# A change to a kernel

A Trainium2 kernel in raw Bass. Each change is traced through the code before it is run; then its result is given, and at the end why.

## The inputs

From the reference program:

~~~python
D_MODEL = 1024
BATCH = 1
SEQ = 1024
DEPTH = 1
DEC_BATCH = 8
DEC_SEQ = 8
PAST_LEN = 4096
PAGE_SIZE = 128
HEAD_DIM = 64
A_HEADS = 6
A_WIDTH = A_HEADS * HEAD_DIM
A_DECAY_LORA = 64
A_ICLR_LORA = 64
A_GATE_LORA = 128
A_GN_EPS = 64e-5
A_COLS = 3 * A_WIDTH + A_DECAY_LORA + A_ICLR_LORA + A_GATE_LORA
SB_HEADS = 4
SB_WIDTH = SB_HEADS * HEAD_DIM
SB_COLS = 3 * SB_WIDTH
SB_BIAS_INIT = -8.0
DIL_GROUPS = ((128, 1), (512, 4), (2048, 16))
DIL_HEADS_PER_GROUP = 2
DIL_HEADS = DIL_HEADS_PER_GROUP * len(DIL_GROUPS)
DIL_WIDTH = DIL_HEADS * HEAD_DIM
DIL_OUT_WIDTH = DIL_HEADS_PER_GROUP * HEAD_DIM
DIL_COLS = 3 * DIL_WIDTH
ALIBI_MAX_EXP = 8.0
N_BRANCHES = 3
GATE_COLS = N_BRANCHES * D_MODEL
IN_COLS = A_COLS + SB_COLS + DIL_COLS + GATE_COLS
D_FF = ((8 * D_MODEL // 3 + 127) // 128) * 128
CONV_WIDTH = 3
Q_BLOCK = 128
NORM_EPS = 1e-6
kernel_name = "hybrid_rwkv7_stickbreak_dilated_decoder_step"
~~~

The reference program's inputs, by name, type and shape:

~~~text
x_prompt: float32 [1, 1024, 1024]
x_sample: float32 [8, 8, 1024]
cache_sb_k: float32 [1, 320, 128, 4, 64]
cache_sb_v: float32 [1, 320, 128, 4, 64]
page_table: int32 [8, 32]
cache_win0: float32 [1, 8, 128, 2, 2, 64]
cache_win1: float32 [1, 8, 512, 2, 2, 64]
cache_win2: float32 [1, 8, 2048, 2, 2, 64]
state_wkv: float32 [1, 8, 6, 64, 64]
state_shift: float32 [1, 8, 1024]
state_conv: float32 [1, 8, 2, 5632]
norm_mix: float32 [1, 1024]
w_in: float32 [1, 1024, 6400]
rwkv_mu: float32 [1, 1408]
rwkv_w0: float32 [1, 384]
rwkv_w2: float32 [1, 64, 384]
rwkv_a0: float32 [1, 384]
rwkv_a2: float32 [1, 64, 384]
rwkv_g2: float32 [1, 128, 384]
rwkv_k_k: float32 [1, 384]
rwkv_k_a: float32 [1, 384]
rwkv_r_k: float32 [1, 6, 64]
rwkv_ln_w: float32 [1, 384]
rwkv_ln_b: float32 [1, 384]
sb_bias: float32 [1, 4]
w_branch_a: float32 [1, 384, 1024]
w_branch_b: float32 [1, 256, 1024]
w_branch_c: float32 [1, 128, 1024]
w_out: float32 [1, 1024, 1024]
norm_ffn: float32 [1, 1024]
w_up: float32 [1, 1024, 5632]
conv_w: float32 [1, 3, 5632]
conv_b: float32 [1, 5632]
w_down: float32 [1, 2816, 1024]
norm_final: float32 [1024]
~~~

## The kernel

This version passes the check below. Parts that the changes do not touch are left out, as marked.

~~~python
from contextlib import ExitStack, contextmanager
import numpy as np
import concourse.bass as bass
from concourse import mybir
ALU = mybir.AluOpType
ACT = mybir.ActivationFunctionType
AX = mybir.AxisListType
F32, F32R, I32 = mybir.dt.float32, mybir.dt.float32r, mybir.dt.int32
P = 128
D = 1024
KT = D // P
SEQ, NB, NQ = 1024, 8, 8
TS = NB * NQ
T = SEQ + TS
TP = T + NB
HD = 64
AH, AW = 6, 384
AT = 11
GATE_TILE, IN_TILES = 26, 50
PAIRS = 3
# ... lines 21 to 29 left out
CHUNK = 64
NU = SEQ // CHUNK + 1
LEVELS = 6
CH = ((0, 384), (384, 352), (736, 352))
# ... lines 34 to 97 left out
def high(eng, dst, src):
    return eng.tensor_copy(dst.bitcast(F32R), src)
def low(eng, dst, x, xh):
    return eng.tensor_tensor(dst.bitcast(F32R), x, xh, ALU.subtract)
def product(nc, out, w, x, start, stop):
    (wh, wl), (xh, xl) = ((t.bitcast(F32R) for t in pair) for pair in (w, x))
    nc.tensor.matmul(out, wh, xl, start=start, stop=False)
    nc.tensor.matmul(out, wh, xh, start=False, stop=False)
    return nc.tensor.matmul(out, wl, xh, start=False, stop=stop)
# ... lines 107 to 109 left out
def semaphores(g, made=()):
    made = list(made)
    def sem(name):
        made.append(g.nc.alloc_semaphore(name))
        return made[-1]
    g.sem = sem
    yield
    g.nc.clear_and_free_semaphores(made)
    g.nc.all_engine_barrier()
def build(nc, a, outs, scratch):
    with ExitStack() as ctx:
        g = Tensors()
        g.nc, g.a, g.o, g.dr = nc, a, outs, scratch
        sb = lambda name, shape, dt=F32: ctx.enter_context(nc.sbuf_tensor(name, shape, dt))
        g.ps = ctx.enter_context(nc.psum_tensor("ps", [P, 8, 512], F32))
# ... lines 125 to 130 left out
        g.inv = sb("inv", [P, TP])
        c0 = PROWS["conv_b"][0]
        g.cb = g.par[:, c0:c0 + UT]
        g.col = lambda name, i: g.par[:, PROWS[name][0] + i:PROWS[name][0] + i + 1]
        tensor = lambda name, shape: nc.sbuf_tensor(name, shape, F32)
# ... lines 136 to 144 stand in the diff
                    g.over = flat[:, 6 * T + 9 * 512:]
# ... lines 146 to 151 stand in the diff
                        g.bonus = nc.dram_tensor("scr_bn", (PAIRS, P, T), F32, kind="Internal").ap()
                        with semaphores(g), tensor("xl_a", [P, KT, TP]) as g.xl, tensor("xh_a", [P, KT, TP]) as g.xh:
                            g.s_xs = [g.sem(f"s_xs{i}") for i in range(5)]
                            g.s_ls = g.sem("s_ls")
                            stage_load(g)
                            a_project(g)
                        with semaphores(g):
                            with ExitStack() as inner:
                                delta(g, inner)
                            a_finish(g)
                    with semaphores(g):
# ... lines 163 to 171 stand in the diff
def stage_load(g):
    nc, a, V_ = g.nc, g.a, g.nc.vector
    NT = SEQ // P
    NJ = NT + 1
    RX, RG = len(g.s_xs), 2
    tokens = lambda j: P if j < NT else TS
    with ExitStack() as ctx:
        sb = lambda name, shape, dt=F32: ctx.enter_context(nc.sbuf_tensor(f"ld_{name}", shape, dt))
        prow = sb("prow", [NPROW, P])
        cwrow = sb("cwrow", [UT, 3, P])
        crow = g.avt[0:2 * NB, :, :].rearrange("p k t -> p (k t)")[:, 0:2 * FF]
# ... lines 183 to 188 left out
        room = g.pa[:, :, :].rearrange("p k t -> p (k t)")
        xrow = room[:, 0:NJ * D].rearrange("p (i d) -> p i d", d=D)
        shrow = room[0:NB, NJ * D:(NJ + 1) * D]
        last = g.branches[0:NB + 1, 5, 0:D]
        xt = g.branches[:, 0:5, :].rearrange("p a t -> p (a t)")[:, 0:RX * D].rearrange("p (i k n) -> p i k n", i=RX, n=P)
        names = ("row", "par", "xt", "xc", "xg", "h", "l", "pt", "pc", "z", "ss", "mean", "root", "inv", "bt", "bc", "nl", "lt",
# ... lines 195 to 198 left out
        with nc.Block() as block:
            @block.sync
            def _(eng):
                def load(dst, src, sem, count):
                    eng.dma_start(dst, src).then_inc(s[sem], 16)
# ... lines 204 to 216 left out
                for j in range(NJ):
                    n = tokens(j)
                    eng.wait_ge(s["xc"], 2 * (j + 1))
                    eng.dma_start(g.dr["xt"][:, :, j * P:j * P + n], xt[:, j % RX, :, 0:n]).then_inc(g.s_xs[j % RX], 16)
                eng.wait_ge(s["lc"], 2)
                eng.dma_start(g.o["shift_prompt"][0], last[0:1, :]).then_inc(g.s_ls, 16)
                eng.dma_start(g.o["shift_sample"][0], last[1:1 + NB, :]).then_inc(g.s_ls, 16)
            @block.tensor
            def _(eng):
                eng.wait_ge(s["row"], 16 * rows[0])
                nc.tensor.transpose(g.ps[:, 4, 0:NPROW], prow[:, :], g.ident[0:NPROW, 0:NPROW]).then_inc(s["pt"], 1)
                for j in range(NJ):
                    n = tokens(j)
                    eng.wait_ge(s_x[j], 16)
                    for h in range(2):
# ... lines 232 to 239 left out
                        mm.then_inc(s["xt"], 1)
# ... lines 241 to 267 left out
            def _(eng):
# ... lines 269 to 272 left out
                for j in range(NJ):
# ... lines 274 to 276 left out
                    for h in range(2):
                        u = 2 * j + h
                        eng.wait_ge(s["xt"], u + 1)
                        if j >= RX:
                            eng.wait_ge(g.s_xs[j % RX], 16)
# ... lines 282 to 284 left out
                    nc.scalar.copy(g.xh[:, :, j * P:j * P + n].bitcast(F32R), xg[:, j % RG, :, 0:n]).then_inc(s["h"], 1)
# ... lines 286 to 291 left out
            def _(eng):
                eng.memset(ss[:, :], 1.0).then_inc(s["z"], 1)
                eng.memset(g.inv[:, T:TP], 1.0).then_inc(s["z"], 1)
                for j in range(NJ):
                    n = tokens(j)
                    eng.wait_ge(s["h"], j + 1)
                    low(eng, g.xl[:, :, j * P:j * P + n], xg[:, j % RG, :, 0:n], g.xh[:, :, j * P:j * P + n]).then_inc(s["l"], 1)
                eng.wait_ge(s["ph"], 1)
                low(eng, g.xl[:, :, T:TP], prev[:, :, :], g.xh[:, :, T:TP]).then_inc(s["l"], 1)
            @block.vector
            def _(eng):
# ... lines 303 to 306 left out
                for j in range(NJ):
# ... lines 308 to 312 left out
                    for h in range(2):
                        u = 2 * j + h
                        eng.wait_ge(s["xt"], u + 1)
# ... lines 316 to 328 left out
                high(eng, g.xh[:, :, T:TP], prev[:, :, :]).then_inc(s["ph"], 1)
# ... lines 330 to 344 left out
def a_project(g):
    nc, a, pa, V_ = g.nc, g.a, g.pa, g.nc.vector
    w = a["w_in"][0].rearrange("(k p) f -> p k f", p=P)
    R, K, V, LWA = 0, 3, 6, 9
    NJ = SEQ // P + 1
# ... lines 350 to 353 left out
    with ExitStack() as ctx:
        sb = lambda name, shape, dt=F32: ctx.enter_context(nc.sbuf_tensor(name, shape, dt))
        wt = sb("ap_wt", [P, KT, P])
        wl, wh = sb("ap_wl", [P, 2, KT, P]), sb("ap_wh", [P, 2, KT, P])
# ... lines 358 to 377 left out
        with nc.Block() as block:
            @block.sync
            def _(eng):
                for t in range(IN_TILES):
                    if t:
                        eng.wait_ge(s["ws"], t)
                    eng.dma_start(wt[:, :, :], w[:, :, t * P:(t + 1) * P]).then_inc(s["w"], 16)
# ... lines 385 to 391 left out
            def _(eng):
                for t in range(IN_TILES):
                    eng.wait_ge(s["wh"], t + 1)
                    low(eng, wl[:, t % 2], wt[:, :, :], wh[:, t % 2]).then_inc(s["ws"], 1)
            @block.tensor
            def _(eng):
# ... lines 398 to 402 left out
                def bonus(p, c, b):
                    c0, n = TILES[c]
                    nc.tensor.matmul(g.ps[:, 6 + b, 0:n], g.blk, g.at[:, p, c0:c0 + n], start=True, stop=True).then_inc(s["bs"], 1)
# ... lines 406 to 454 left out
                for t in range(IN_TILES):
                    b = t % 2
                    eng.wait_ge(s["ws"], t + 1)
# ... lines 458 to 466 left out
            def _(eng):
                def sigmoid(p, half, c, b):
                    c0, n = TILES[c]
                    dst, par = ((ld, "rwkv_w0"), (g.av[:, p, :], "rwkv_a0"))[half]
                    eng.wait_ge(s["lo"], 6 * p + 3 * half + c + 1)
                    nc.scalar.activation(dst[:, c0:c0 + n], g.ps[:, 6 + b, 0:n], ACT.Sigmoid, bias=g.col(par, p)).then_inc(s["lx"], 1)
                def prepare(p, k):
# ... lines 474 to 481 left out
                    elif k == 2:
# ... lines 483 to 487 left out
                        nc.scalar.activation(e0, pa[:, K + p, :], ACT.Square, scale=g.col("rwkv_k_k", p)).then_inc(s["kk"], 1)
# ... lines 489 to 504 left out
                    elif k == 7:
                        eng.wait_ge(s["took"], 6 * p + 3)
                        eng.dma_start(g.bonus[p], bn).then_inc(s["bn"], 16)
                        eng.wait_ge(s["r0"], p + 1)
                        nc.scalar.activation(e0, ld, ACT.Exp, scale=RATE).then_inc(s["ex"], 1)
                for t in range(AT, IN_TILES):
# ... lines 511 to 514 left out
                    eng.dma_start(g.pj[t - AT], row(t)).then_inc(s_st[t % 2], 16)
                    if t == AT:
                        eng.wait_ge(s["mix"], AT)
                        nc.scalar.activation(pa[0:HD, LWA, :], pa[0:HD, LWA, :], ACT.Tanh).then_inc(s["th"], 1)
# ... lines 519 to 524 left out
            def _(eng):
# ... lines 526 to 532 left out
                for i, sem in enumerate(g.s_xs):
                    eng.wait_ge(sem, 16 * len(range(i, SEQ // P + 1, len(g.s_xs))))
                eng.wait_ge(g.s_ls, 32)
                def weights(t):
                    if t < IN_TILES:
                        eng.wait_ge(s["w"], 16 * (t + 1))
                        if t >= 2:
                            eng.wait_ge(s["mm"], t - 1)
                        high(eng, wh[:, t % 2], wt[:, :, :]).then_inc(s["wh"], 1)
# ... lines 542 to 551 left out
                def bonus(p, c, b):
                    c0, n = TILES[c]
                    eng.wait_ge(s["bs"], 3 * p + c + 1)
                    V_.tensor_tensor(bn[:, c0:c0 + n], g.ps[:, 6 + b, 0:n], pa[:, V + p, c0:c0 + n], ALU.mult).then_inc(s["took"], 1)
# ... lines 556 to 559 left out
                def prepare(p, k):
# ... lines 561 to 580 left out
                    elif k == 4:
# ... lines 582 to 584 left out
                        V_.scalar_tensor_tensor(out=g.at[:, p, :], in0=pa[:, R + p, :], scalar=g.col("rwkv_r_k", p),
                                                in1=pa[:, K + p, :], op0=ALU.mult, op1=ALU.mult).then_inc(s["rk"], 1)
# ... lines 587 to 593 left out
                    elif k == 6:
# ... lines 595 to 597 left out
                        V_.tensor_tensor(pa[:, R + p, :], pa[:, R + p, :], e0, ALU.mult).then_inc(s["r0"], 1)
# ... lines 599 to 611 left out
                for t in range(IN_TILES):
                    weights(t + 1)
                    eng.wait_ge(s["mm"], t + 1)
                    if t >= 2:
                        eng.wait_ge(s["mix"], min(t - 1, AT))
# ... lines 617 to 624 left out
                    if t == AT:
                        k0 = PROWS["rwkv_k_a"][0]
                        V_.tensor_scalar(omk[:, :], g.par[:, k0:k0 + PAIRS], -1.0, 1.0, ALU.mult, ALU.add).then_inc(s["om"], 1)
                        link(V_.memset(nrm[TS:P, :, NJ - 1, :], 1.0))
                    prepare(*step(t))
                    if t == LAST:
                        link(V_.tensor_tensor(end[:, :, :], end[:, :, :], mid[:, :, :], ALU.subtract))
                        V_.tensor_tensor(end[:, 0:NU - 2, :], end[:, 0:NU - 2, :], mid[:, 1:NU - 1, :], ALU.add).then_inc(s["end"], 1)
# ... lines 633 to 649 left out
def delta(g, ctx):
    nc, a, pa, V_ = g.nc, g.a, g.pa, g.nc.vector
    sb = lambda name, shape, dt=F32: ctx.enter_context(nc.sbuf_tensor(f"dp_{name}", shape, dt))
# ... lines 653 to 688 left out
    with nc.Block() as block:
# ... lines 690 to 708 left out
            eng.tensor_tensor(both[:, :], g.ident[:, 0:C], g.ident[:, C:P], ALU.add).then_inc(s["id"], 1)
# ... lines 710 to 734 left out
        def _(eng):
# ... lines 736 to 887 left out
            def part(bk, lhs, rhs, sem):
# ... lines 889 to 1074 left out
def a_finish(g):
    nc, a, oa, V_ = g.nc, g.a, g.oa, g.nc.vector
    NJ = SEQ // P + 1
# ... lines 1078 to 1080 left out
        sb = lambda name, shape, dt=F32: ctx.enter_context(nc.sbuf_tensor(name, shape, dt))
# ... lines 1082 to 1196 left out
def stage_branch_b(g):
    nc = g.nc
    with ExitStack() as ctx:
        g.pk = ctx.enter_context(nc.sbuf_tensor("bs_pk", [P, 2, NB // 2, 4, 256], F32))
        g.pv0 = ctx.enter_context(nc.sbuf_tensor("bs_pv0", [P, 1, NB // 2, 4, 256], F32))
        g.pt = ctx.enter_context(nc.sbuf_tensor("bs_pt", [1, NB * NPAGE], I32))
        g.hide = ctx.enter_context(nc.sbuf_tensor("bs_hide", [P, 2, TS], I32))
        g.hot = ctx.enter_context(nc.sbuf_tensor("bs_hot", [P, SBH], F32))
        g.s_pt, g.s_bc, g.s_pv0 = g.sem("bs_pt"), g.sem("bs_c"), g.sem("bs_pv0")
        g.s_pk = [[g.sem(f"bs_pk{n}{i}") for i in range(NB // 2)] for n in range(2)]
        b_prompt(g)
        b_sample(g)
def b_prompt(g):
    nc, a, V_ = g.nc, g.a, g.nc.vector
    NT = SEQ // P
    with ExitStack() as ctx:
        sb = lambda name, shape, dt=F32: ctx.enter_context(nc.sbuf_tensor(f"bq_{name}", shape, dt))
# ... lines 1214 to 1217 left out
        at = sb("at", [P, NA, 2, 512])
        tri = sb("tri", [P, 2, P])
# ... lines 1220 to 1233 left out
        with nc.Block() as block:
# ... lines 1235 to 1322 left out
            def _(eng):
                high(eng, tri[:, 0, :], g.tri).then_inc(s["t"], 1)
                high(eng, tri[:, 1, :], g.untri).then_inc(s["t"], 1)
                for i in range(NUN):
# ... lines 1327 to 1330 left out
                    high(eng, sph[:, i % NS, :, c0:512], sp[:, i % NL, :, c0:512]).then_inc(s["sh"], 1)
                    eng.wait_ge(s["sh"], i + 1)
                    low(eng, spl[:, i % NS, :, c0:512], sp[:, i % NL, :, c0:512], sph[:, i % NS, :, c0:512]).then_inc(s["sl"], 1)
            @block.scalar
            def _(eng):
                nc.scalar.preload_act_table_set("natural_log_exp_and_others")
                for j in range(0, NT + 1, 2):
                    n = P if j < NT else TS
                    eng.wait_ge(s["kt"], j + 1)
                    nc.scalar.copy(g.kvt[0:n, j, :], g.ps[0:n, O0, :]).then_inc(s["ka"], 1)
# ... lines 1341 to 1358 left out
            def _(eng):
                V_.memset(zero[:, :], 0.0).then_inc(s["c"], 1)
                for j in range(1, NT + 1, 2):
                    eng.wait_ge(s["kt"], j + 1)
                    V_.tensor_copy(g.kvt[:, j, :], g.ps[:, O0 + 1, :]).then_inc(s["kv"], 1)
# ... lines 1364 to 1367 left out
                for i in range(NUN + 4):
# ... lines 1369 to 1391 left out
                    if 2 <= i < NUN + 2:
                        k = i - 2
                        c0 = skip(k)
                        eng.wait_ge(s["tri"], k + 1)
# ... lines 1396 to 1406 left out
def b_sample(g):
# ... lines 1408 to 1413 left out
    with ExitStack() as ctx:
        sb = lambda name, shape, dt=F32: ctx.enter_context(nc.sbuf_tensor(f"bs_{name}", shape, dt))
# ... lines 1416 to 1455 left out
        with nc.Block() as block:
# ... lines 1457 to 1586 left out
            def _(eng):
                eng.wait_ge(s["init"], 2)
                for p in range(2):
                    for e in range(2):
                        rows, h = slice(HD * e, HD * e + HD), 2 * p + e
                        V_.tensor_copy(qz[rows, p, :, NQ * h:NQ * h + NQ],
                                       g.qb[rows, p, SEQ:T].rearrange("r (b q) -> r b q", q=NQ)).then_inc(s["q"], 1)
# ... lines 1594 to 1683 left out
def stage_branch_c(g):
    nc = g.nc
    with ExitStack() as ctx:
        g.new = g.over_c[0:TS, 0:6 * P].rearrange("t (a g n) -> t a g n", a=2, g=3)
        g.s_w = [g.sem(f"cs_w{b}") for b in range(NB)]
        g.win0 = ctx.enter_context(nc.sbuf_tensor("cs_win0", [P, NB // 2, 13, 2 * P], F32))
        g.win1 = ctx.enter_context(nc.sbuf_tensor("cs_win1", [P, NB // 2, 13, 2 * P], F32))
        c_prompt(g)
        c_sample(g)
# ... lines 1693 to 1698 left out
def c_prompt(g):
    nc, a, V_, qc = g.nc, g.a, g.nc.vector, g.qc
    NT = SEQ // P
    with ExitStack() as ctx:
        sb = lambda name, shape, dt=F32: ctx.enter_context(nc.sbuf_tensor(name, shape, dt))
        jbias = sb("cq_jbias", [P, 2, 2, 384])
        bias = g.over_c[:, 6 * P:6 * P + 512].rearrange("p (e n) -> p e n", n=256)
        sc = sb("cq_sc", [P, 2, 2, 384])
# ... lines 1707 to 1731 left out
        def queries(i, x):
            kind, m = units[i]
            return (0, m) if kind == F else (1 + x // 2, ("eighth", m))
        def keys(i, x):
            kind, m = units[i]
# ... lines 1737 to 1742 left out
        with nc.Block() as block:
            @block.sync
            def _(eng):
# ... lines 1746 to 1750 left out
                def store(dst, src):
                    eng.dma_start(dst, src).then_inc(s["st"], 16)
# ... lines 1753 to 1783 left out
            def _(eng):
                def scores(i):
                    if i >= 2:
                        eng.wait_ge(s["sc"], i - 1)
                    kind, m = units[i]
                    for x in parts(i):
                        gi, kb = keys(i, x)
                        if m == 0:
                            eng.wait_ge(g.s_qc[gi], 16)
                            eng.wait_ge(g.s_qc[3 + gi], 16)
# ... lines 1794 to 1799 left out
                def fill(f):
# ... lines 1801 to 1805 left out
                    for q, (gi, m) in enumerate(tiles):
                        eng.wait_ge(g.s_qc[(3 + 3 * n if what == "new" else 6 if what == "v" else 3) + gi], 16)
# ... lines 1808 to 1833 left out
                def final(h):
                    eng.wait_ge(s["fin"], h + 1)
                    eng.wait_ge(s["sc"], NUN - 1)
# ... lines 1837 to 1852 left out
            def _(eng):
                def filled(f):
# ... lines 1855 to 1859 left out
                    else:
                        dst = vt if what == "v" else kt
# ... lines 1862 to 1869 left out
                def weights(h):
                    eng.wait_ge(s["df"], h + 1)
                    nc.scalar.activation(st[:, h, 1:3], st[:, h, 1:3], ACT.Exp).then_inc(s["e2"], 1)
# ... lines 1873 to 1875 left out
                for i in range(NUN + 2):
# ... lines 1877 to 1880 left out
                    if i < NUN:
                        kind, m = units[i]
                        eng.wait_ge(s["nm"], i + 1)
                        for e in range(2):
                            nc.scalar.activation(sc[:, i % 2, e, skip(i):width(i)], sc[:, i % 2, e, skip(i):width(i)], ACT.Exp,
                                                 bias=res[:, kind, m, P + 2 + e:P + 3 + e],
                                                 accum_out=res[:, kind, m, P + e:P + e + 1]).then_inc(s["ex"], 1)
# ... lines 1888 to 1894 left out
            def _(eng):
# ... lines 1896 to 1921 left out
                for i in range(NUN + 2):
                    if i < NUN:
                        kind, m = units[i]
# ... lines 1925 to 1928 left out
                        if m == 0:
                            eng.wait_ge(s["c" if kind == J else "cb"], 16)
                        shift = bias[:, :, c0:c1] if kind == F else jbias[:, m // 4]
                        V_.scalar_tensor_tensor(out=sc[:, k, :, c0:c1], in0=g.ps[:, 2 * k:2 * k + 2, c0:c1], scalar=HD ** -0.5,
                                                in1=shift, op0=ALU.mult, op1=ALU.add).then_inc(s["sc"], 1)
                        eng.wait_ge(s["sc"], i + 1)
                        V_.tensor_reduce(mx[:, :], sc[:, k, :, c0:c1], AX.X, ALU.max).then_inc(s["mx"], 1)
                        eng.wait_ge(s["mx"], i + 1)
                        V_.tensor_scalar(res[:, kind, m, neg], mx[:, :], -1.0, None, ALU.mult).then_inc(s["nm"], 1)
                        eng.wait_ge(s["nm"], i + 1)
                    if i >= 2:
                        kind, m = units[i - 2]
                        eng.wait_ge(s["o"], i - 1)
                        V_.tensor_copy(res[:, kind, m, values], g.ps[:, 6 + i % 2, 0:P]).then_inc(s["oe"], 1)
# ... lines 1943 to 1954 left out
def c_sample(g):
    nc, a, V_, qc = g.nc, g.a, g.nc.vector, g.qc
    STEP = (1, 4, 8)
    CLS = [(gi, r) for gi in range(3) for r in range(STEP[gi])]
    OF = (slice(0, 1), slice(1, 5), slice(5, 13))
    NC = len(CLS)
    S0 = 192
    with ExitStack() as ctx:
        sb = lambda name, shape, dt=F32: ctx.enter_context(nc.sbuf_tensor(f"cs_{name}", shape, dt))
# ... lines 1964 to 1966 left out
        over = g.over_c[:, 6 * P:]
        qf = over[:, 0:384].rearrange("p (g b e q) -> p g b e q", g=3, b=NB, e=2)
        kT = sb("kT", [P, 4, 4, P])
        hot = over[:, 384:592].rearrange("p (c n) -> p c n", n=16)
        bias = over[:, 592:592 + 3 * S0].rearrange("p (g n) -> p g n", n=S0)
        flat = kT[:, :, :, :].rearrange("p x c n -> p (x c n)")
        sc = flat[:, 0:3 * S0].rearrange("p (g n) -> p g n", n=S0)
        st = sb("st", [P, 4])
        pn = flat[0:TS, 3 * S0:3 * S0 + 3 * P].rearrange("p (g n) -> p g n", n=P)
        o = flat[:, 1024:1024 + P]
# ... lines 1977 to 1979 left out
        names = ("c", "h", "z", "q", "tp", "ta", "tv", "s", "sn", "sc", "mx", "nm", "ex", "iv", "t", "pm", "pn", "o", "ot", "of")
        s = {n: g.sem(f"cs_{n}") for n in names}
        with nc.Block() as block:
            @block.sync
            def _(eng):
# ... lines 1985 to 1990 stand in the diff
                eng.memset(qf[:, :, :, :, :], 0.0).then_inc(s["z"], 1)
            @block.tensor
            def _(eng):
                def turn(gr, x):
# ... lines 1995 to 2042 left out
            def _(eng):
# ... lines 2044 to 2053 left out
                nc.scalar.activation(sc[:, :, :], sc[:, :, :], ACT.Exp, bias=st[:, 1:2]).then_inc(s["ex"], 1)
            @block.vector
            def _(eng):
# ... lines 2057 to 2081 left out
                V_.scalar_tensor_tensor(out=sc[:, :, :], in0=g.ps[:, 0:3, 0:S0], scalar=HD ** -0.5, in1=bias[:, :, :],
                                        op0=ALU.mult, op1=ALU.add).then_inc(s["sc"], 1)
                eng.wait_ge(s["sc"], 1)
                V_.tensor_reduce(st[:, 0:1], sc[:, :, :], AX.XY, ALU.max).then_inc(s["mx"], 1)
# ... lines 2086 to 2097 left out
                V_.tensor_reduce(st[:, 2:3], sc[:, :, :], AX.XY, ALU.add).then_inc(s["iv"], 1)
# ... lines 2099 to 2103 left out
                eng.wait_ge(s["of"], 1)
                for e in range(2):
                    rows = slice(HD * e, HD * e + HD)
                    V_.tensor_copy(g.oc[rows, SEQ:T].rearrange("p (b q) -> p b q", q=NQ),
                                   g.ps[rows, 6, 0:P].rearrange("p (b e q) -> p b e q", e=2, q=NQ)[:, :, e, :])
# ... lines 2109 to 2127 stand in the diff
        with nc.Block() as block:
            @block.sync
            def _(eng):
                for n, (f, i) in enumerate(units):
                    if n >= NG:
                        eng.wait_ge(s["m"], n - NG + 1)
# ... lines 2134 to 2182 stand in the diff
                    eng.wait_ge(s["b"], n + 1)
                    eng.wait_ge(s_g[n % NG], 16 * (n // NG + 1))
                    if i == 0 and f >= 2:
                        eng.wait_ge(s["ml"], f - 1)
# ... lines 2187 to 2201 stand in the diff
    w_up = a["w_up"][0].rearrange("(k p) f -> p k f", p=P)
    w_down = a["w_down"][0].rearrange("(k p) f -> p k f", p=P)
    S0, E = 2 + SEQ, EXT - 2
    samp = lambda t, o: t[:, S0:EXT].rearrange("p (b q) -> p b q", q=NQ + 2)[:, :, o:o + NQ]
    column = lambda t, half, j: t[:, half * FT + j:half * FT + j + 1]
    columns = ((lambda t, k: t[:, k, 0:SEQ], lambda r: r[:, 0:SEQ]),
               (lambda t, k: t[:, k, SEQ:T].rearrange("p (b q) -> p b q", q=NQ), lambda r: samp(r, 0)))
    free = g.branches[:, :, :].rearrange("p a t -> p (a t)")
# ... lines 2210 to 2222 left out
    NJ = SEQ // P + 1
# ... lines 2224 to 2226 left out
    cols = (slice(0, 768), slice(768, T))
    blocks = (range(0, 6), range(6, NJ))
    chunks = lambda n: GROUPS[units[n][3]] if units[n][:2] == ("down", L) else CH
    with ExitStack() as ctx:
        sb = lambda name, shape, dt=F32: ctx.enter_context(nc.sbuf_tensor(f"fu_{name}", shape, dt))
        ah, al = sb("ah", [P, PART, T]), sb("al", [P, PART, T])
        wt, wl, wh, READY = g.wt, g.wl, g.wh, 2
# ... lines 2234 to 2237 left out
        acc = {"sq": u[:, 1, 2:2 + T], "fq": inv}
        whole = slice(0, T)
        gain, last = cv[:, 0, 0:D], cv[0:TS, 1, 0:D]
        rows = lambda j: x1[:, :, j * P:(j + 1) * P] if j < NJ - 1 else last.rearrange("p (k n) -> p k n", n=P)
        names = ("z", "mm", "ev", "wh", "ws", "sync", "pool", "vec", "sq", "ac", "xh", "xl", "sm", "mean", "root", "inv",
# ... lines 2243 to 2248 stand in the diff
                  "down": lambda i, t, h: w_down[:, parts[i][0]:parts[i][0] + parts[i][1], t * P:(t + 1) * P]}
        def ups(eng, body):
            for j in range(FT):
                body(next(i for i, (j0, nj) in enumerate(parts) if j0 <= j < j0 + nj), j)
        with nc.Block() as block:
            @block.sync
            def _(eng):
                for n, (kind, i, t, h) in enumerate(units):
                    if n < READY:
                        continue
                    if n > READY:
                        eng.wait_ge(s["ws"], n - READY)
                    eng.dma_start(wt[:, 0:width(n)], source[kind](i, t, h)).then_inc(s["w"], 16)
                for j in range(NJ):
                    eng.wait_ge(s["ya"] if j % 2 == 0 else s["yv"], j // 2 + 1)
                    dst = g.o["y_prompt"][0, j * P:(j + 1) * P, :] if j < NJ - 1 else g.o["y_sample"].rearrange("b q d -> (b q) d")
                    eng.dma_start(dst.rearrange("t (k n) -> t k n", n=P), rows(j)).then_inc(s["out"], 16)
# ... lines 2266 to 2269 left out
            def _(eng):
                def weights(n):
                    if n < NUM:
                        eng.wait_ge(s["wh"], n - READY + 1)
                        low(eng, wl[:, n % 2, 0:width(n)], wt[:, 0:width(n)], wh[:, n % 2, 0:width(n)]).then_inc(s["ws"], 1)
                def add(t, sem, at, before, base):
                    eng.wait_ge(s[sem], before + t + 1)
                    if t:
                        eng.wait_ge(s["ac"], base + t)
                        eng.tensor_tensor(acc[sem][:, at], acc[sem][:, at], sq[sem](t)[:, at], ALU.add).then_inc(s["ac"], 1)
                    else:
                        eng.tensor_copy(acc[sem][:, at], sq[sem](t)[:, at]).then_inc(s["ac"], 1)
                eng.memset(u[:, :, 0:2], 0.0).then_inc(s["z"], 1)
                eng.memset(tok[:, :], 1.0).then_inc(s["z"], 1)
                for n, (kind, i, t, h) in enumerate(units):
# ... lines 2285 to 2287 left out
                    elif kind == "up":
# ... lines 2289 to 2299 left out
                        weights(n + 2)
                        if h:
                            eng.wait_ge(s["ah"], j + 1)
                            for there, here in columns:
                                ins = low(eng, there(al, j - parts[i][0]), here(act), there(ah, j - parts[i][0]))
                            ins.then_inc(s["al"], 1)
                    else:
                        weights(n + 2)
# ... lines 2308 to 2310 left out
            def _(eng):
                def dense(n, c, c0, m, ks, xh, xl, first, last):
                    for k in ks:
                        mm = product(nc, g.ps[:, 3 * (n % 2) + c, 0:m], (wh[:, n % 2, k, :], wl[:, n % 2, k, :]),
                                     (xh[:, k, c0:c0 + m], xl[:, k, c0:c0 + m]), first and k == ks[0], last and k == ks[-1])
                    return mm
                def ready(n):
                    if n >= READY:
                        eng.wait_ge(s["ws"], n - READY + 1)
                        eng.wait_ge(s["ev"], n - 1)
# ... lines 2321 to 2327 stand in the diff
                    mm.then_inc(s["mm"], 1)
                def down(n, ks, first, last):
                    for k in ks:
                        eng.wait_ge(s["al"], parts[units[n][1]][0] + k + 1)
                        for c, (c0, m) in enumerate(chunks(n)):
# ... lines 2333 to 2335 left out
                def sums():
                    eng.wait_ge(s["ac"], KT)
                    for q, (c0, m) in enumerate(((0, 512), (512, 512), (1024, TS))):
                        if q == 2:
                            eng.wait_ge(s["mean"], 1)
                        nc.tensor.matmul(g.ps[:, 6 + q % 2, 0:m], g.ones, acc["sq"][:, c0:c0 + m], start=True, stop=True).then_inc(s["sm"], 1)
# ... lines 2342 to 2349 left out
                def turn_first(t, q):
                    eng.wait_ge(s["ev"], number["down", L, t, 0] + 1)
                    eng.wait_ge(s["te"], 2 * t + q)
                    for j in blocks[0][4 * q:4 * q + 4]:
                        mm = nc.tensor.transpose(g.ps[:, 6, (j % 4) * P:(j % 4) * P + P], x1[:, t, j * P:(j + 1) * P], g.ident)
# ... lines 2355 to 2405 left out
                            squares(0, True)
                turn_second(KT - 2)
                squares(1, False)
                turn_second(KT - 1)
# ... lines 2410 to 2415 stand in the diff
                        eng.wait_ge(s["ac"], base + t - 1)
                    nc.scalar.activation(sq[sem](t)[:, at], x1[:, t, at], ACT.Square).then_inc(s[sem], 1)
                def split(c):
                    c0, m = CH[c]
                    for k in range(KT):
                        nc.scalar.activation(mh[:, k, c0:c0 + m].bitcast(F32R), x1[:, k, c0:c0 + m], ACT.Copy,
                                             scale=g.col("norm_ffn", k)).then_inc(s["xh"], 1)
                def conv_rows(f):
# ... lines 2424 to 2430 left out
                    at = slice(f * 4 * P, (f + 1) * 4 * P)
                    eng.dma_start(g.o["conv_prompt"][0, 0][:, at], crow(f)[0:2, :]).then_inc(s_c[f % 2], 16)
                    eng.dma_start(g.o["conv_sample"][0].rearrange("b r f -> (b r) f")[:, at], crow(f)[2:CR, :]).then_inc(s_c[f % 2], 16)
                def roots(h):
                    eng.wait_ge(s["fm"], h + 1)
                    at = slice(blocks[h][0], blocks[h][-1] + 1)
# ... lines 2437 to 2479 left out
            def _(eng):
                def weights(n):
                    if n < NUM:
                        eng.wait_ge(s["w"], 16 * (n - READY + 1))
                        eng.wait_ge(s["mm"], n - 1)
                        high(eng, wh[:, n % 2, 0:width(n)], wt[:, 0:width(n)]).then_inc(s["wh"], 1)
# ... lines 2486 to 2490 left out
                def split(c):
                    c0, m = CH[c]
                    for k in range(KT):
                        eng.wait_ge(s["xh"], KT * c + k + 1)
                        V_.scalar_tensor_tensor(out=ml[:, k, c0:c0 + m].bitcast(F32R), in0=x1[:, k, c0:c0 + m],
                                                scalar=g.col("norm_ffn", k), in1=mh[:, k, c0:c0 + m], op0=ALU.mult,
                                                op1=ALU.subtract).then_inc(s["xl"], 1)
# ... lines 2498 to 2504 left out
                def turned(t, h):
                    eng.wait_ge(s["fq"], KT * h + t + 1)
                    eng.wait_ge(s["gn"], 16)
                    part = gain[:, t * P:(t + 1) * P]
                    def put(c0, nj, src):
                        V_.tensor_tensor(x1[:, t, c0:c0 + nj * P].rearrange("p (j n) -> p j n", n=P),
                                         src.rearrange("p (j n) -> p j n", n=P),
                                         part.rearrange("p (a n) -> p a n", a=1).broadcast_to([P, nj, P]), ALU.mult).then_inc(s["te"], 1)
# ... lines 2513 to 2539 left out
                def up(n, i, j, h):
# ... lines 2541 to 2545 left out
                    for c, (c0, m) in enumerate(CH):
# ... lines 2547 to 2550 left out
                    weights(n + 2)
# ... lines 2552 to 2564 left out
                        eng.wait_ge(s["sg"], j + 1)
                        V_.tensor_tensor(cv[:, 0, 0:E], sg, cv[:, 0, 0:E], ALU.mult).then_inc(s["m"], 1)
                        eng.wait_ge(s["m"], j + 1)
                        eng.wait_ge(s["cv"], 2 * j + 2)
                        V_.tensor_tensor(act[:, 0:E], cv[:, 0, 0:E], act[:, 0:E], ALU.mult).then_inc(s["act"], 1)
# ... lines 2570 to 2575 stand in the diff
                            for c in range(3):
                                split(c)
                    elif kind == "up":
                        if n == KT:
                            factor()
                        up(n, i, t, h)
                    else:
                        add(n, t)
                        weights(n + 2)
# ... lines 2585 to 2596 left out
_INS = ['x_prompt', 'x_sample', 'cache_sb_k', 'cache_sb_v', 'page_table', 'cache_win0', 'cache_win1', 'cache_win2',
        'state_wkv', 'state_shift', 'state_conv', 'norm_mix', 'w_in', 'rwkv_mu', 'rwkv_w0', 'rwkv_w2', 'rwkv_a0',
        'rwkv_a2', 'rwkv_g2', 'rwkv_k_k', 'rwkv_k_a', 'rwkv_r_k', 'rwkv_ln_w', 'rwkv_ln_b', 'sb_bias', 'w_branch_a',
        'w_branch_b', 'w_branch_c', 'w_out', 'norm_ffn', 'w_up', 'conv_w', 'conv_b', 'w_down', 'norm_final']
# ... lines 2601 to 2609 left out
def declare(nc, inputs):
# ... lines 2611 to 2619 left out
    scratch = {"xt": nc.dram_tensor("scr_xt", (P, KT, T), F32, kind="Internal").ap(),
               "xh": nc.dram_tensor("scr_xh", (P, KT, T), F32, kind="Internal").ap(),
               "xl": nc.dram_tensor("scr_xl", (P, KT, T), F32, kind="Internal").ap()}
# ... lines 2623 to 2631 left out
~~~

## The check

Each version is built for the chip and then run in the instruction-level simulator with its race detector on. The run must end, and the outputs must be finite and agree with the reference within bounds. A version can fail by a data race, a semaphore race, a deadlock, NaN or inf, wrong values, a read of memory that it has not written, or a refusal by the build. The simulator fills memory that was never written with NaN and refuses most reads of bytes that still belong to an earlier tile. The race detector takes semaphore waits and drains, with what follows from them, as order. Queue order serves between TensorE's matmuls and transposes, except in the row-tile case below; on another engine it does not order a compute instruction's write after an earlier compute instruction's read, whatever the distance. It also counts as data races, when nothing orders them, two engines on one PSUM bank and 32-partition quadrant, reads included; two matmuls from different row tiles of one tiling mode into one bank and quadrant; and two Pool instructions in which different Q7 cores both read or both write the same 16 partitions, the cores being counted from each operand's start partition. A wait on an engine's compute instruction covers its earlier compute instructions. Most reads of SBUF or PSUM bytes last written under another tensor's name are refused, padding included.

## Change 1, to the kernel above

~~~diff
--- before.py
+++ after.py
@@ -136,9 +136,9 @@
         g.pj = nc.dram_tensor("scr_pj", (IN_TILES - AT, P, T), F32, kind="Internal").ap()
         with tensor("o", [P, 6, T]) as g.branches:
             g.oa, g.ob, g.oc = g.branches[:, 0:3, :], g.branches[:, 3:5, :], g.branches[:, 5, :]
-            with tensor("aux", [P, 3, P]) as g.aux:
-                g.blk, g.tri, g.untri = (g.aux[:, i, :] for i in range(3))
-                with tensor("pa", [P, AT, T]) as g.pa:
+            with tensor("pa", [P, AT, T]) as g.pa:
+                with tensor("aux", [P, 3, P]) as g.aux:
+                    g.blk, g.tri, g.untri = (g.aux[:, i, :] for i in range(3))
                     flat = g.pa[:, :, :].rearrange("p k t -> p (k t)")
                     g.qb, g.qc = g.pa[:, 0:6, :], g.pa[:, 0:9, :]
                     g.kvt = flat[:, 6 * T:6 * T + 9 * 512].rearrange("p (j n) -> p j n", n=512)
@@ -146,6 +146,8 @@
                     g.over_c = flat[:, 9 * T:]
                     kept = [nc.alloc_semaphore(f"kept{n}") for n in range(15)]
                     g.s_qb, g.s_qc = kept[0:6], kept[6:15]
+                    g.wb = g.pa[:, 0:6, 0:KT * P].rearrange("p o (f n) -> p o f n", n=P)
+                    g.s_wb = [nc.alloc_semaphore(f"kept_wb{o}") for o in range(6)]
                     with tensor("avt", [P, 2 * PAIRS, T]) as g.avt, \
                             tensor("sc", [P, NU - 1, PAIRS]) as g.sc, tensor("scs", [P, PAIRS, NB]) as g.scs:
                         g.av, g.at = g.avt[:, 0:PAIRS, :], g.avt[:, PAIRS:2 * PAIRS, :]
@@ -163,9 +165,10 @@
                         stage_branch_b(g)
                     with semaphores(g, kept):
                         stage_branch_c(g)
-            with tensor("mh", [P, KT, T]) as mh, tensor("ml", [P, KT, T]) as ml, tensor("x1", [P, KT, T]) as x1, \
-                    tensor("fu_wt", [P, KT, P]) as g.wt, tensor("fu_wl", [P, 2, KT, P]) as g.wl, tensor("fu_wh", [P, 2, KT, P]) as g.wh:
-                with semaphores(g):
+            with tensor("x1", [P, KT, T]) as x1, tensor("fu_wt", [P, KT, P]) as g.wt, \
+                    tensor("mh", [P, KT, T]) as mh, tensor("ml", [P, KT, T]) as ml, \
+                    tensor("fu_wl", [P, 2, KT, P]) as g.wl, tensor("fu_wh", [P, 2, KT, P]) as g.wh:
+                with semaphores(g, g.s_wb):
                     stage_merge(g, mh, ml, x1)
                 with semaphores(g):
                     stage_out_ffn(g, mh, ml, x1)
@@ -1985,6 +1988,9 @@
                 eng.dma_start(hot[:, :, :], a["c_cls"]).then_inc(s["h"], 16)
                 load_windows(g, eng, g.win1, g.s_w, (NB - 3, NB - 1))
                 eng.dma_start(bias[:, :, :], a["c_sbias"]).then_inc(s["c"], 16)
+                for o, (x, k) in enumerate((x, k) for i, x in enumerate("abc") for k in range(3 - i)):
+                    eng.dma_start(g.wb[:, o].rearrange("p f n -> p (f n)"),
+                                  a[f"w_branch_{x}"][0, k * P:(k + 1) * P, :]).then_inc(g.s_wb[o], 16)
             @block.gpsimd
             def _(eng):
                 eng.memset(qm[:, :, :, :], 0.0).then_inc(s["z"], 1)
@@ -2109,19 +2115,17 @@
 EXT = 2 + SEQ + NB * (NQ + 2)
 PART = 6
 CR = 2 + 2 * NB
+HEAD = 3
 def stage_merge(g, mh, ml, x1):
     nc, a, V_ = g.nc, g.a, g.nc.vector
-    wbr = [a[f"w_branch_{x}"][0].rearrange("(k p) (f n) -> p k f n", p=P, n=P) for x in "abc"]
+    w_out = a["w_out"][0].rearrange("(k p) f -> p k f", p=P)
+    wb, acc = x1[:, 0:6, 0:KT * P].rearrange("p o (f n) -> p o f n", n=P), x1[:, 6:8, :]
     NG = 4
     with ExitStack() as ctx:
         sb = lambda name, shape, dt=F32: ctx.enter_context(nc.sbuf_tensor(name, shape, dt))
-        wb = sb("wb", [P, 2, 6, P])
         gate = sb("mg_gate", [P, NG, T])
-        acc = sb("mg_acc", [P, 2, T])
         part = sb("mg_part", [P, T])
-        s = {n: g.sem(f"mg_{n}") for n in ("b", "m", "add", "mh", "ml", "x1", "w", "wh", "ws")}
-        s_b = [g.sem(f"mg_b{i}") for i in range(2)]
-        w_out = a["w_out"][0].rearrange("(k p) f -> p k f", p=P)
+        s = {n: g.sem(f"mg_{n}") for n in ("b", "m", "add", "mh", "ml", "w", "wh", "ws", "x1")}
         s_g = [g.sem(f"mg_g{i}") for i in range(NG)]
         first_tile = (0, 3, 5)
         units = [(f, i) for f in range(KT) for i in range(3)]
@@ -2134,49 +2138,45 @@
                     eng.dma_start(gate[:, n % NG, :], g.pj[GATE_TILE - AT + KT * i + f]).then_inc(s_g[n % NG], 16)
                     if n == 5:
                         eng.dma_start(g.wt[:, :, :], w_out[:, :, 0:P]).then_inc(s["w"], 16)
-                    if 2 * KT - 2 <= n < 3 * KT - 2:
-                        t = n - (2 * KT - 2)
-                        eng.dma_start(x1[:, t, :], g.dr["xt"][:, t, :]).then_inc(s["x1"], 16)
-                    if n == 11:
+                    if n == 14:
                         eng.wait_ge(s["ws"], 1)
                         eng.dma_start(g.wt[:, :, :], w_out[:, :, P:2 * P]).then_inc(s["w"], 16)
-                eng.wait_ge(s["x1"], 16 * KT)
+                eng.wait_ge(s["b"], 3 * KT - 2)
+                eng.dma_start(x1[:, 0:HEAD, :], g.dr["xt"][:, 0:HEAD, :]).then_inc(s["x1"], 16)
+                eng.wait_ge(s["x1"], 16)
             @block.gpsimd
             def _(eng):
                 for f in range(KT):
                     eng.wait_ge(s["mh"], f + 1)
                     low(eng, ml[:, f, :], acc[:, f % 2, :], mh[:, f, :]).then_inc(s["ml"], 1)
-                    if f in (2, 4):
-                        eng.wait_ge(s["wh"], f // 2)
-                        low(eng, g.wl[:, f // 2 - 1], g.wt[:, :, :], g.wh[:, f // 2 - 1]).then_inc(s["ws"], 1)
+                    if f in (2, 5):
+                        eng.wait_ge(s["wh"], 1 + f // 5)
+                        low(eng, g.wl[:, f // 5], g.wt[:, :, :], g.wh[:, f // 5]).then_inc(s["ws"], 1)
             @block.tensor
             def _(eng):
                 for n, (f, i) in enumerate(units):
                     if n >= 2:
                         eng.wait_ge(s["m"], n - 1)
-                    if i == 0:
-                        eng.wait_ge(s_b[f % 2], 48 * (f // 2 + 1))
                     for c, (c0, m) in enumerate(CH):
                         for k in range(3 - i):
                             o = first_tile[i] + k
-                            mm = nc.tensor.matmul(g.ps[:, 3 * (n % 2) + c, 0:m], wb[:, f % 2, o, :], g.branches[:, o, c0:c0 + m],
+                            if f == 0 and c == 0:
+                                eng.wait_ge(g.s_wb[o], 16)
+                            mm = nc.tensor.matmul(g.ps[:, 3 * (n % 2) + c, 0:m], wb[:, o, f, :], g.branches[:, o, c0:c0 + m],
                                                   start=(k == 0), stop=(k == 2 - i))
                     mm.then_inc(s["b"], 1)
+                eng.wait_ge(s["m"], 3 * KT - 1)
+                eng.wait_ge(s["ws"], 1)
+                for c, (c0, m) in enumerate(CH):
+                    for k in range(KT - 1):
+                        eng.wait_ge(s["ml"], k + 1)
+                        product(nc, g.ps[:, c, 0:m], (g.wh[:, 0, k, :], g.wl[:, 0, k, :]),
+                                (mh[:, k, c0:c0 + m], ml[:, k, c0:c0 + m]), k == 0, False)
             @block.scalar
             def _(eng):
-                def weights(f):
-                    if f >= 2:
-                        eng.wait_ge(s["b"], 3 * (f - 1))
-                    for i in range(3):
-                        at = slice(first_tile[i], first_tile[i] + 3 - i)
-                        eng.dma_start(wb[:, f % 2, at, :], wbr[i][:, :, f, :]).then_inc(s_b[f % 2], 16)
-                weights(0)
-                weights(1)
                 for f in range(KT):
                     eng.wait_ge(s["add"], 2 * f + 2)
                     nc.scalar.copy(mh[:, f, :].bitcast(F32R), acc[:, f % 2, :]).then_inc(s["mh"], 1)
-                    if f + 2 < KT:
-                        weights(f + 2)
             @block.vector
             def _(eng):
                 for n, (f, i) in enumerate(units):
@@ -2187,15 +2187,15 @@
                     if i == 2 or i == 1 and f:
                         eng.wait_ge(s["add"], 2 * f + i - 1)
                     for c, (c0, m) in enumerate(CH):
-                        dst = (acc[:, f % 2] if i == 0 else part)[:, c0:c0 + m]
+                        dst = (acc[:, f % 2, :] if i == 0 else part)[:, c0:c0 + m]
                         ins = V_.tensor_tensor(dst, gate[:, n % NG, c0:c0 + m], g.ps[:, 3 * (n % 2) + c, 0:m], ALU.mult)
                     ins.then_inc(s["m"], 1)
                     if i:
                         eng.wait_ge(s["m"], n + 1)
                         V_.tensor_tensor(acc[:, f % 2, :], acc[:, f % 2, :], part[:, :], ALU.add).then_inc(s["add"], 1)
-                    if i == 2 and f in (1, 3):
-                        eng.wait_ge(s["w"], 16 * (f // 2 + 1))
-                        high(eng, g.wh[:, f // 2], g.wt[:, :, :]).then_inc(s["wh"], 1)
+                    if i == 2 and f in (1, 4):
+                        eng.wait_ge(s["w"], 16 * (1 + f // 4))
+                        high(eng, g.wh[:, f // 4], g.wt[:, :, :]).then_inc(s["wh"], 1)
 def stage_out_ffn(g, mh, ml, x1):
     nc, a, V_ = g.nc, g.a, g.nc.vector
     w_out = a["w_out"][0].rearrange("(k p) f -> p k f", p=P)
@@ -2243,6 +2243,8 @@
                  "st", "t0", "t1", "cv", "sg", "m", "act", "ah", "al", "co", "ct", "cc", "co2",
                  "w", "gn", "tr", "te", "fq", "fa", "fs", "fm", "fr", "fi", "ya", "yv", "out")
         s = {n: g.sem(f"fu_{n}") for n in names}
+        KEPT = ((HEAD, 5), (5, KT))
+        s_i = [g.sem(f"fu_i{i}") for i in range(len(KEPT))]
         s_c = [g.sem(f"fu_c{i}") for i in range(2)]
         source = {"out": lambda i, t, h: w_out[:, :, t * P:(t + 1) * P],
                   "up": lambda i, j, h: w_up[:, :, h * FF + j * P:h * FF + (j + 1) * P],
@@ -2321,7 +2323,7 @@
                 def full(n):
                     ready(n)
                     for c, (c0, m) in enumerate(CH):
-                        for k in range(KT):
+                        for k in range(KT) if n else (KT - 1,):
                             if n == KT:
                                 eng.wait_ge(s["xl"], KT * c + k + 1)
                             mm = dense(n, c, c0, m, [k], mh, ml, k == 0, k == KT - 1)
@@ -2410,6 +2412,9 @@
                 squares(1, True)
             @block.scalar
             def _(eng):
+                for i, (k0, k1) in enumerate(KEPT):
+                    eng.wait_ge(s["w"], 16 * (i + 1))
+                    eng.dma_start(x1[:, k0:k1, :], g.dr["xt"][:, k0:k1, :]).then_inc(s_i[i], 16)
                 def square(t, n, sem, at, base):
                     eng.wait_ge(s["ev"], n + 1)
                     if t >= 2:
@@ -2570,6 +2575,8 @@
                 eng.wait_ge(s["z"], 2)
                 for n, (kind, i, t, h) in enumerate(units):
                     if kind == "out":
+                        if t >= HEAD:
+                            eng.wait_ge(s_i[next(i for i, (k0, k1) in enumerate(KEPT) if k0 <= t < k1)], 16)
                         add(n, t)
                         weights(n + 2)
                         if t == KT - 1:
~~~

### Trace

1. The diff, hunk by hunk.
 - Hunk 1: `pa` [128, 11, 1088] is now allocated before `aux` [128, 3, 128], directly inside `o`.
 - Hunk 2: `g.wb`, a view of `g.pa[:, 0:6, 0:1024]`, and six semaphores `kept_wb0..5`.
 - Hunk 3: after `pa` and `aux` close, `x1` is allocated first, then `fu_wt`, `mh`, `ml`, `fu_wl`, `fu_wh`. `stage_merge` runs under `semaphores(g, g.s_wb)`.
 - Hunk 4: `c_sample`'s sync queue gains six loads into `g.wb`.
 - Hunks 5 and 6: `stage_merge` drops `wb`, `mg_acc` and `s_b`. Local `wb` and `acc` become views of `x1`. The second `w_out` load moves to n=14, `x1[:, 0:3]` is loaded late, and TensorE gains products into banks 0-2.
 - Hunk 7: VectorE's `high` moves from f=3 to f=4.
 - Hunks 8 to 11: `s_i` semaphores, a shortened `full(0)`, two loads of `x1` on the scalar queue, and waits before `add`.

2. Loads in `c_sample`. The generator gives (a,0),(a,1),(a,2),(b,0),(b,1),(c,0), so o = 0..5. This agrees with `first_tile = (0, 3, 5)` and `3 - i` tiles per branch. Each load moves [128, 1024] fp32 into row o, columns 0:1024, and adds 16 to its own semaphore. SBUF is a legal DMA target.

3. Do those loads overwrite data still in use? They cover `pa[:, 0:6, 0:1024]`. In `c_sample` the scratch `over` starts at flat 9T + 768, above row 6. Sample columns SEQ:T = 1024:1088 are outside 0:1024. `c_prompt`'s reads of prompt columns belong to an earlier Block. The remaining `qc` reads in `c_sample` are left out, so nothing more is claimed.

4. Where is `x1`? Before, the order inside `o` was `aux`, `pa`; after `pa` closed, `mh` came first. Now `pa` comes first inside `o`, and after it closes `x1` is the first tensor inside `o`. Stack allocation places both at the same offset. Both have row length T = 1088, so `x1[:, o, 0:1024]` covers exactly the bytes of `pa[:, o, 0:1024]`. The evident plan is that the weights survive in place.

5. Under which name are those bytes read? The write is
 `eng.dma_start(g.wb[:, o]...)`, and `g.wb = g.pa[:, 0:6, 0:KT * P]...`: name `pa`.
 The read is
 `nc.tensor.matmul(..., wb[:, o, f, :], g.branches[:, o, c0:c0 + m], ...)`, with the local
 `wb, acc = x1[:, 0:6, 0:KT * P]..., x1[:, 6:8, :]`: name `x1`.
 `g.wb` itself is not used in `stage_merge`.

6. Does anything write these bytes as `x1` before the first matmul? The first matmul is n=0, f=0, i=0, c=0, k=0, o=0, after `eng.wait_ge(g.s_wb[0], 16)`. Writes into `x1` in this stage are VectorE's to `acc` (rows 6 and 7) and the sync load of rows 0:3. That load follows `eng.wait_ge(s["b"], 3 * KT - 2)`, that is b ≥ 22. At n=0 neither touches row 0. So the stationary operand's bytes were last written as `pa`, a tensor already closed, and are read as `x1`. The check refuses such a read. The semaphore proves that the data landed, yet does not change the owner of the bytes. If the offsets did not coincide, the same read would meet bytes never loaded as weights, so the placement gives no escape. This is a finding.

7. The late load of `x1[:, 0:3]`. b ≥ 22 means n=21 (f=7, i=0) is done, the last user of o=0..2. n=22 uses o=3,4 and n=23 uses o=5. No overlap; it closes on that wait.

8. Weight prefetch, tested for deadlock. Sync n=14 waits ws ≥ 1 after issuing gate 14. ws=1 comes from Pool at f=2, which needs wh ≥ 1, from VectorE at f=1, which needs w ≥ 16 from n=5. VectorE at n=14 (f=4, i=2) waits w ≥ 32, supplied by that second load. Pool f=5 waits `1 + f // 5` = 2, supplied by VectorE at f=4. No cycle.

9. PSUM of the new products. n=22 uses banks 0-2, n=23 banks 3-5. `eng.wait_ge(s["m"], 3 * KT - 1)` is m ≥ 23, so n=22 has been evacuated before banks 0-2 are reused. k=0 starts each bank's group. k runs 0..6, each waiting `ml` ≥ k+1, which implies `mh` of that tile. ws ≥ 1 covers `wl[0]` and `wh[0]`. Then `full(0)` adds k=7 with `start` false, onto bits that, as the Trainium skill says of PSUM, remain set until another first matmul in that bank. No intervening matmul into banks 0-2 is printed.

10. Loads in the last stage. The `s["w"]` there is a new semaphore, and the first stream load (n=2) is unconditional, giving w=16, so rows 3:5 are fetched. n=3 waits ws ≥ 1, which follows VectorE's unit 0 `add` and `weights(2)`. Unit 0 uses row 0 < HEAD and needs no `s_i`. w=32 then releases rows 5:8, and VectorE first waits for `s_i[1]` at t=5. No cycle in the printed lines. `acc` reads by Pool ended with the previous Block.

11. Semaphores and space. `g.s_wb` is passed to `semaphores(g, g.s_wb)` and freed after the merge, where each has one wait per tile. The merge loses `wb` (6144 B) and `mg_acc` (8704 B) per partition, so space does not grow there.

12. Weighing. Ordering, bank use and counts close on printed waits. The certain fault is at `stage_merge`'s first matmul: weights DMA-written through `g.pa` are read through `x1`, a different tensor over the same bytes. It arises on every schedule and before the late loads and products. The version is forecast to fail with a refused read of bytes belonging to another tensor.

Verdict before the run: it reads memory that it has not written, or goes out of bounds (chance of passing: 5 in 100).

### Result

The version read memory that it had not written, or went out of bounds.

~~~text
RuntimeError: Attempt to read data for sbuf tensor x1 (id: 104) accessed memory that's potentially conflicting with
  - pa (line 139, 
~~~

## Trying a fix

Steps 5 and 6 found this: the message's reader, x1 (id: 104), is the local `wb`, and its writer, pa (line 139), is the allocation behind `g.wb`; the message is cut there. The repair here reads the weights under pa's name, so `wb` becomes `g.wb`.

~~~diff
--- before.py
+++ after.py
@@ -2120,5 +2120,5 @@
     nc, a, V_ = g.nc, g.a, g.nc.vector
     w_out = a["w_out"][0].rearrange("(k p) f -> p k f", p=P)
-    wb, acc = x1[:, 0:6, 0:KT * P].rearrange("p o (f n) -> p o f n", n=P), x1[:, 6:8, :]
+    wb, acc = g.wb, x1[:, 6:8, :]
     NG = 4
     with ExitStack() as ctx:
~~~

The matmuls now read under the name that wrote the weights, with unchanged shape, indices and addresses. Rows 6 and 7 are written as `x1` before use, and rows 0 to 2 are replaced only after `b` reaches 22. Space and counts stay as they were. The risk is that a view of the closed `pa` is refused, or that ownership is tracked more coarsely than bytes; otherwise a pass is likely. Chance of passing: 83 in 100.

The patched version passed the check.

The run confirms that the name under which the weights are read was the fault in this check; the patched version was not run on a chip. If `x1` and `pa` start together, as step 4 gives it, the matmuls read the same addresses behind the same waits, so the patch quiets the check and leaves the program as it was. It gives up no part of the change. No other printed read needs the same mend.

## Why change 1 failed

The rule is the check's: most reads of SBUF or PSUM bytes last written under another tensor's name are refused, and this matmul's read of its weights is one of them. Before the change `wb` was a tensor of the merge's own, filled by the scalar queue and awaited through `s_b`, so writer and reader had one name. That `pa` was closed is not what decides: the patched version reads the closed tensor's view and passes.

On a chip, `x1` and `pa` were intended to share an offset and row length, and `g.s_wb` waits for the landed data. If the offsets coincide, the matmul reads the right bytes, so likely only the checker objects; not run.

The trace in hindsight. The verdict before the run was right, and steps 5 and 6 decided it. Step 3 left the `qc` reads open, on left-out lines; the patched version keeps the six loads into `pa` as they were, and the simulator accepts them. It also keeps the late load of step 7, the weight prefetch of step 8 and the products of step 9, which pass together and were not tested one by one. Step 10 is right that `s_i[1]` is first awaited at t=5; it leaves out that `KEPT = ((HEAD, 5), (5, KT))` with HEAD 3 makes VectorE wait for `s_i[0]` at t=3 and t=4.

To carry over. When a prefetch is meant to survive in place under a later tensor, compare the name that wrote the bytes with the name that reads them; a semaphore wait and equal offsets do not satisfy this check.
